# Dilated-attention pair: zero-padded per-head value and query tiles, so score and output matmuls use the full 128-row, 128-column array

A Trainium2 kernel in Tile, reviewed for correctness before it was run.

## The reference

~~~python
import math
import jax, jax.numpy as jnp
from jax import lax
import numpy as np
D_MODEL = 2048
BATCH = 1
SEQ = 512
DEPTH = 1
N_MIXERS = 4
MIX_WIDTH = D_MODEL
GROUP_W = MIX_WIDTH // N_MIXERS
S5_CH_PER_GROUP = 16
S5_GROUPS = GROUP_W // S5_CH_PER_GROUP
S5_STATE = 64
S5_DT_MIN = 0.001
S5_DT_MAX = 0.1
POOL_WINDOWS = (2, 4, 8, 16)
POOL_CH = GROUP_W // len(POOL_WINDOWS)
CONV_WIDTH = 31
ATT_HEADS = 8
ATT_HEAD_DIM = GROUP_W // ATT_HEADS
DILATED_PATTERNS = ((128, 1), (512, 4), (2048, 16))
ATT_BLOCK = 128
REL_BUCKETS = 32
REL_MAX_DIST = 2048
MEM_LEN = 256
X_HEADS = 4
X_HEAD_DIM = 128
X_WIDTH = X_HEADS * X_HEAD_DIM
D_FF = 4 * D_MODEL
NORM_EPS = 1e-6
NEG_INF = -1e30
IN_WIDTH = GROUP_W + GROUP_W + 2 * GROUP_W + 3 * GROUP_W
kernel_name = 'hymba_style_multimixer_trunk'
F32 = jnp.float32
def rmsnorm(x, g):
    xf = x.astype(F32)
    y = xf * lax.rsqrt(jnp.mean(xf * xf, axis=-1, keepdims=True) + NORM_EPS)
    return (y * g.astype(F32)).astype(x.dtype)
def layernorm(x, g, b):
    xf = x.astype(F32)
    xc = xf - jnp.mean(xf, axis=-1, keepdims=True)
    y = xc * lax.rsqrt(jnp.mean(xc * xc, axis=-1, keepdims=True) + NORM_EPS)
    return (y * g.astype(F32) + b.astype(F32)).astype(x.dtype)
def group_rmsnorm(y, g, out_dtype):
    Bsz, L, _ = y.shape
    yf = y.astype(F32).reshape(Bsz, L, N_MIXERS, GROUP_W)
    yf = yf * lax.rsqrt(jnp.mean(yf * yf, axis=-1, keepdims=True) + NORM_EPS)
    return (yf.reshape(Bsz, L, MIX_WIDTH) * g.astype(F32)).astype(out_dtype)
def _cmul(ar, ai, br, bi):
    return ar * br - ai * bi, ar * bi + ai * br
def s5_mixer(u, lam_re, lam_im, log_dt, b_re, b_im, c_re, c_im, d_skip, w_glu):
    Bsz, L, _ = u.shape
    uf = u.astype(F32).reshape(Bsz, L, S5_GROUPS, S5_CH_PER_GROUP)
    lr = lam_re.astype(F32)
    li = lam_im.astype(F32)
    dt = jnp.exp(log_dt.astype(F32))[:, None]
    mag = jnp.exp(lr * dt)
    ab_r, ab_i = mag * jnp.cos(li * dt), mag * jnp.sin(li * dt)
    den = lr * lr + li * li
    nr, ni = ab_r - 1.0, ab_i
    f_r = (nr * lr + ni * li) / den
    f_i = (ni * lr - nr * li) / den
    bb_r, bb_i = _cmul(f_r[..., None], f_i[..., None], b_re.astype(F32), b_im.astype(F32))
    bu_r = jnp.einsum('gnc,blgc->blgn', bb_r, uf)
    bu_i = jnp.einsum('gnc,blgc->blgn', bb_i, uf)
    a_r = jnp.broadcast_to(ab_r, bu_r.shape)
    a_i = jnp.broadcast_to(ab_i, bu_i.shape)
    def combine(e1, e2):
        a1r, a1i, b1r, b1i = e1
        a2r, a2i, b2r, b2i = e2
        ar, ai = _cmul(a2r, a2i, a1r, a1i)
        br, bi = _cmul(a2r, a2i, b1r, b1i)
        return ar, ai, br + b2r, bi + b2i
    _, _, xr, xi = lax.associative_scan(combine, (a_r, a_i, bu_r, bu_i), axis=1)
    y = jnp.einsum('gcn,blgn->blgc', c_re.astype(F32), xr) - jnp.einsum('gcn,blgn->blgc', c_im.astype(F32), xi)
    y = y.reshape(Bsz, L, GROUP_W) + d_skip.astype(F32) * uf.reshape(Bsz, L, GROUP_W)
    g = jax.nn.gelu(y)
    out = g * jax.nn.sigmoid(jnp.einsum('blc,cd->bld', g, w_glu.astype(F32)))
    return out.astype(u.dtype)
def pool_mixer(u, pool_w, pool_scale):
    Bsz, L, _ = u.shape
    uf = u.astype(F32).reshape(Bsz, L, len(POOL_WINDOWS), POOL_CH)
    cs = jnp.cumsum(uf, axis=1)
    t = jnp.arange(L)
    pooled = []
    for gi, w in enumerate(POOL_WINDOWS):
        c = cs[:, :, gi]
        shifted = jnp.pad(c, ((0, 0), (w, 0), (0, 0)))[:, :L]
        cnt = jnp.minimum(t + 1, w).astype(F32)[None, :, None]
        pooled.append((c - shifted) / cnt - uf[:, :, gi])
    p = jnp.stack(pooled, axis=2)
    y = jnp.einsum('blgc,gcd->blgd', p, pool_w.astype(F32)).reshape(Bsz, L, GROUP_W)
    return (y * pool_scale.astype(F32)).astype(u.dtype)
def conv_mixer(u, w_dw, b_dw, ln_g, ln_b, w_pw):
    val, gate = jnp.split(u, 2, axis=-1)
    h = val * jax.nn.sigmoid(gate)
    h = lax.conv_general_dilated(h, w_dw[:, None, :], window_strides=(1,),
                                 padding=((CONV_WIDTH - 1, 0),),
                                 dimension_numbers=('NWC', 'WIO', 'NWC'),
                                 feature_group_count=GROUP_W) + b_dw
    h = jax.nn.silu(layernorm(h, ln_g, ln_b))
    return jnp.einsum('blc,cd->bld', h, w_pw)
def _t5_bucket(dist):
    n = np.maximum(dist, 0)
    max_exact = REL_BUCKETS // 2
    large = max_exact + (np.log(np.maximum(n, 1) / max_exact) / np.log(REL_MAX_DIST / max_exact)
                         * (REL_BUCKETS - max_exact)).astype(np.int64)
    large = np.minimum(large, REL_BUCKETS - 1)
    return np.where(n < max_exact, n, large).astype(np.int32)
def _dilated_branch(q, k, v, rel_bias, window, dilation):
    Bsz, L, H, E = q.shape
    Ls = L // dilation
    nb = -(-Ls // ATT_BLOCK)
    pad = nb * ATT_BLOCK - Ls
    def to_sub(t):
        t = t.reshape(Bsz, Ls, dilation, H, E).transpose(0, 2, 3, 1, 4)
        return jnp.pad(t, ((0, 0), (0, 0), (0, 0), (0, pad), (0, 0)))
    def band(t):
        t = jnp.pad(t, ((0, 0), (0, 0), (0, 0), (ATT_BLOCK, 0), (0, 0)))
        t = t.reshape(Bsz, dilation, H, nb + 1, ATT_BLOCK, E)
        return jnp.concatenate([t[:, :, :, :-1], t[:, :, :, 1:]], axis=4)
    qb = to_sub(q).reshape(Bsz, dilation, H, nb, ATT_BLOCK, E)
    kb = band(to_sub(k))
    vb = band(to_sub(v))
    s = jnp.einsum('bdhnqe,bdhnke->bdhnqk', qb, kb, preferred_element_type=F32) * (E ** -0.5)
    a_idx = np.arange(ATT_BLOCK)[:, None]
    b_idx = np.arange(2 * ATT_BLOCK)[None, :]
    sub_dist = a_idx + ATT_BLOCK - b_idx
    key_idx = np.arange(nb)[:, None, None] * ATT_BLOCK - ATT_BLOCK + b_idx[None]
    valid = (sub_dist >= 0) & (sub_dist <= window // dilation) & (key_idx >= 0)
    bucket = _t5_bucket(sub_dist * dilation)
    bias = jnp.transpose(rel_bias[jnp.asarray(bucket)], (2, 0, 1)).astype(F32)
    s = s + bias[None, None, :, None]
    s = jnp.where(jnp.asarray(valid)[None, None, None], s, NEG_INF)
    m = jnp.max(s, axis=-1, keepdims=True)
    p = jnp.exp(s - m)
    den = jnp.sum(p, axis=-1, keepdims=True)
    o = jnp.einsum('bdhnqk,bdhnke->bdhnqe', p, vb.astype(F32)) / den
    lse = (m + jnp.log(den))[..., 0]
    o = o.reshape(Bsz, dilation, H, nb * ATT_BLOCK, E)[:, :, :, :Ls]
    o = o.transpose(0, 3, 1, 2, 4).reshape(Bsz, L, H, E)
    lse = lse.reshape(Bsz, dilation, H, nb * ATT_BLOCK)[:, :, :, :Ls]
    lse = lse.transpose(0, 3, 1, 2).reshape(Bsz, L, H)
    return o, lse
def dilated_attention(qkv, rel_bias):
    Bsz, L, _ = qkv.shape
    q, k, v = [t.reshape(Bsz, L, ATT_HEADS, ATT_HEAD_DIM) for t in jnp.split(qkv, 3, axis=-1)]
    outs, lses = [], []
    for window, dilation in DILATED_PATTERNS:
        o, lse = _dilated_branch(q, k, v, rel_bias, window, dilation)
        outs.append(o)
        lses.append(lse)
    wts = jax.nn.softmax(jnp.stack(lses, axis=0), axis=0)
    o = jnp.einsum('pblh,pblhe->blhe', wts, jnp.stack(outs, axis=0))
    return o.reshape(Bsz, L, GROUP_W).astype(qkv.dtype)
def cross_attention(h, mem_n, w_xq, w_xk, w_xv, w_xo):
    Bsz, L, _ = h.shape
    M = mem_n.shape[1]
    q = jnp.einsum('bld,de->ble', h, w_xq).reshape(Bsz, L, X_HEADS, X_HEAD_DIM)
    k = jnp.einsum('bmd,de->bme', mem_n, w_xk).reshape(Bsz, M, X_HEADS, X_HEAD_DIM)
    v = jnp.einsum('bmd,de->bme', mem_n, w_xv).reshape(Bsz, M, X_HEADS, X_HEAD_DIM)
    s = jnp.einsum('blhe,bmhe->bhlm', q, k, preferred_element_type=F32) * (X_HEAD_DIM ** -0.5)
    p = jax.nn.softmax(s, axis=-1)
    o = jnp.einsum('bhlm,bmhe->blhe', p, v.astype(F32)).reshape(Bsz, L, X_WIDTH).astype(h.dtype)
    return jnp.einsum('ble,ed->bld', o, w_xo)
def setup_inputs(seed: int = 0) -> dict:
    key = jax.random.key(seed)
    ks = iter(jax.random.split(key, 48))
    def nrm(shape, scale):
        return jax.random.normal(next(ks), shape, F32) * scale
    def gain(shape):
        return 1.0 + nrm(shape, 0.02)
    x = nrm((BATCH, SEQ, D_MODEL), 1.0)
    mem = nrm((BATCH, MEM_LEN, D_MODEL), 1.0)
    rel_bias = nrm((REL_BUCKETS, ATT_HEADS), 0.2)
    mem_norm_g = gain((D_MODEL,))
    norm_mix_g = gain((DEPTH, D_MODEL))
    w_in = nrm((DEPTH, D_MODEL, IN_WIDTH), D_MODEL ** -0.5)
    s5_lam_re = -0.5 * jnp.exp(nrm((DEPTH, S5_GROUPS, S5_STATE), 0.02))
    s5_lam_im = math.pi * jnp.arange(S5_STATE, dtype=F32) + nrm((DEPTH, S5_GROUPS, S5_STATE), 0.02)
    s5_log_dt = jax.random.uniform(next(ks), (DEPTH, S5_GROUPS), F32,
                                   math.log(S5_DT_MIN), math.log(S5_DT_MAX))
    s5_b_re = nrm((DEPTH, S5_GROUPS, S5_STATE, S5_CH_PER_GROUP), (2 * S5_CH_PER_GROUP) ** -0.5)
    s5_b_im = nrm((DEPTH, S5_GROUPS, S5_STATE, S5_CH_PER_GROUP), (2 * S5_CH_PER_GROUP) ** -0.5)
    s5_c_re = nrm((DEPTH, S5_GROUPS, S5_CH_PER_GROUP, S5_STATE), 0.5)
    s5_c_im = nrm((DEPTH, S5_GROUPS, S5_CH_PER_GROUP, S5_STATE), 0.5)
    s5_d = nrm((DEPTH, GROUP_W), 1.0)
    s5_w_glu = nrm((DEPTH, GROUP_W, GROUP_W), GROUP_W ** -0.5)
    pool_w = nrm((DEPTH, len(POOL_WINDOWS), POOL_CH, POOL_CH), POOL_CH ** -0.5)
    pool_scale = gain((DEPTH, GROUP_W))
    conv_w_dw = nrm((DEPTH, CONV_WIDTH, GROUP_W), CONV_WIDTH ** -0.5)
    conv_b_dw = nrm((DEPTH, GROUP_W), 0.02)
    conv_ln_g = gain((DEPTH, GROUP_W))
    conv_ln_b = nrm((DEPTH, GROUP_W), 0.02)
    conv_w_pw = nrm((DEPTH, GROUP_W, GROUP_W), GROUP_W ** -0.5)
    grp_norm_g = gain((DEPTH, MIX_WIDTH))
    w_out = nrm((DEPTH, MIX_WIDTH, D_MODEL), MIX_WIDTH ** -0.5)
    norm_x_g = gain((DEPTH, D_MODEL))
    w_xq = nrm((DEPTH, D_MODEL, X_WIDTH), D_MODEL ** -0.5)
    w_xk = nrm((DEPTH, D_MODEL, X_WIDTH), D_MODEL ** -0.5)
    w_xv = nrm((DEPTH, D_MODEL, X_WIDTH), D_MODEL ** -0.5)
    w_xo = nrm((DEPTH, X_WIDTH, D_MODEL), X_WIDTH ** -0.5)
    norm_mlp_g = gain((DEPTH, D_MODEL))
    w_up = nrm((DEPTH, D_MODEL, D_FF), D_MODEL ** -0.5)
    w_down = nrm((DEPTH, D_FF, D_MODEL), D_FF ** -0.5)
    norm_final_g = gain((D_MODEL,))
    return {'x': x, 'mem': mem, 'rel_bias': rel_bias, 'mem_norm_g': mem_norm_g,
            'norm_mix_g': norm_mix_g, 'w_in': w_in,
            's5_lam_re': s5_lam_re, 's5_lam_im': s5_lam_im, 's5_log_dt': s5_log_dt,
            's5_b_re': s5_b_re, 's5_b_im': s5_b_im, 's5_c_re': s5_c_re, 's5_c_im': s5_c_im,
            's5_d': s5_d, 's5_w_glu': s5_w_glu,
            'pool_w': pool_w, 'pool_scale': pool_scale,
            'conv_w_dw': conv_w_dw, 'conv_b_dw': conv_b_dw, 'conv_ln_g': conv_ln_g,
            'conv_ln_b': conv_ln_b, 'conv_w_pw': conv_w_pw,
            'grp_norm_g': grp_norm_g, 'w_out': w_out,
            'norm_x_g': norm_x_g, 'w_xq': w_xq, 'w_xk': w_xk, 'w_xv': w_xv, 'w_xo': w_xo,
            'norm_mlp_g': norm_mlp_g, 'w_up': w_up, 'w_down': w_down,
            'norm_final_g': norm_final_g}
def reference(x, mem, rel_bias, mem_norm_g, norm_mix_g, w_in,
              s5_lam_re, s5_lam_im, s5_log_dt, s5_b_re, s5_b_im, s5_c_re, s5_c_im, s5_d, s5_w_glu,
              pool_w, pool_scale, conv_w_dw, conv_b_dw, conv_ln_g, conv_ln_b, conv_w_pw,
              grp_norm_g, w_out, norm_x_g, w_xq, w_xk, w_xv, w_xo,
              norm_mlp_g, w_up, w_down, norm_final_g):
    mem_n = rmsnorm(mem, mem_norm_g)
    h = x
    for l in range(DEPTH):
        xn = rmsnorm(h, norm_mix_g[l])
        proj = jnp.einsum('bld,dc->blc', xn, w_in[l])
        u_a, u_b, u_c, qkv = jnp.split(proj, [GROUP_W, 2 * GROUP_W, 4 * GROUP_W], axis=-1)
        y_a = s5_mixer(u_a, s5_lam_re[l], s5_lam_im[l], s5_log_dt[l], s5_b_re[l], s5_b_im[l],
                       s5_c_re[l], s5_c_im[l], s5_d[l], s5_w_glu[l])
        y_b = pool_mixer(u_b, pool_w[l], pool_scale[l])
        y_c = conv_mixer(u_c, conv_w_dw[l], conv_b_dw[l], conv_ln_g[l], conv_ln_b[l], conv_w_pw[l])
        y_d = dilated_attention(qkv, rel_bias)
        y = group_rmsnorm(jnp.concatenate([y_a, y_b, y_c, y_d], axis=-1), grp_norm_g[l], h.dtype)
        h = h + jnp.einsum('blc,cd->bld', y, w_out[l])
        h = h + cross_attention(rmsnorm(h, norm_x_g[l]), mem_n, w_xq[l], w_xk[l], w_xv[l], w_xo[l])
        hn = rmsnorm(h, norm_mlp_g[l])
        h = h + jnp.einsum('blf,fd->bld', jnp.square(jax.nn.relu(jnp.einsum('bld,df->blf', hn, w_up[l]))), w_down[l])
    return rmsnorm(h, norm_final_g)
_drawn_inputs = setup_inputs
def setup_inputs(seed=0):
    import zlib
    import numpy as np
    out = dict(_drawn_inputs(seed))
    spreads = {}
    factors = {'mem_norm_g': 8.0,
     'norm_mix_g': 3.051,
     's5_lam_re': 54.832,
     'pool_scale': 7.466,
     'conv_b_dw': 4.042,
     'conv_ln_g': 6.698,
     'conv_ln_b': 7.899,
     'grp_norm_g': 3.834,
     'norm_x_g': 8.0,
     'norm_mlp_g': 10.499,
     'norm_final_g': 7.582}
    for name, (base, spread) in spreads.items():
        noise = np.random.default_rng([zlib.crc32(name.encode()), seed]).standard_normal(out[name].shape)
        drawn = base * np.exp(spread * noise) if base else spread * noise
        out[name] = __import__('jax').numpy.asarray(drawn.astype(out[name].dtype))
    for name, factor in factors.items():
        out[name] = (out[name] * factor).astype(out[name].dtype)
    return out
~~~

## The kernel before

This version passed the check below.

Parts that the change does not touch are left out, as marked.

~~~python
import math
from contextlib import ExitStack
import numpy as np
import concourse.bass as bass
import concourse.tile as tile
from concourse import mybir
from concourse._compat import with_exitstack
from concourse.masks import make_identity
F32 = mybir.dt.float32
F32R = mybir.dt.float32r
I32 = mybir.dt.int32
AF = mybir.ActivationFunctionType
OP = mybir.AluOpType
AX = mybir.AxisListType
PSUM = bass.MemoryType.PSUM
DRAM = bass.MemoryType.DRAM
P = 128
L = 512
D = 2048
KT = D // P
GW = 512
NG = 4
EPS = 1e-6
NEG = -1e30
HEADS = 8
MEM = 256
XH = 4
DFF = 8192
FC = 8
TAPS = 31
WINS = (2, 4, 8, 16)
PAD = 32
VEC = {}
# ... lines 34 to 39 left out
NVEC = _n
SIN_C = [(-1.0) ** k * math.pi ** (2 * k + 1) / math.factorial(2 * k + 1) for k in range(8)]
COS_C = [(-1.0) ** k * math.pi ** (2 * k) / math.factorial(2 * k) for k in range(9)]
EXP_C = [1.0 / math.factorial(k) for k in range(9)]
TWO_PI = 6.283185
# ... lines 45 to 48 left out
def trunk(ctx, tc, A, out):
    nc = tc.nc
    V, S, T, G, Q = nc.vector, nc.scalar, nc.tensor, nc.gpsimd, nc.sync
    URGENT = 100000
    def urgent():
        return tc.high_priority(offset=URGENT)
    def pool(name, bufs=1, **kw):
        return ctx.enter_context(tc.tile_pool(name=name, bufs=bufs, **kw))
    cp = pool("consts")
    wa = ExitStack()
    wp = wa.enter_context(tc.tile_pool(name="weights", bufs=1))
    ap = wa.enter_context(tc.tile_pool(name="acts", bufs=1))
    ps = pool("psum", space=PSUM)
    dr = pool("dram", space=DRAM)
    vec = cp.tile([P, NVEC], F32, name="vec")
# ... lines 64 to 68 left out
    ident = cp.tile([P, P], F32, name="ident")
    make_identity(nc, ident)
    ones = cp.tile([P, P], F32, name="ones")
    G.memset(ones, 1.0)
    cols = cp.tile([P, 4], F32, name="cols")
    for i, v in enumerate((math.pi / 2, -math.pi / 2, -0.25, -0.5)):
        G.memset(cols[:, i:i + 1], v)
    with tc.high_priority(offset=2 * URGENT):
        S.activation(ones[:, :1], ones[:, :1], AF.Copy)
    half_pi, m_half_pi, m_quarter, m_half = (cols[:, i:i + 1] for i in range(4))
    def psum_mm():
        t = ps.tile([P, L], F32, name="mm", bufs=3)
        return t
    def psum_two():
        return [ps.tile([P, L], F32, name="two", bufs=2) for _ in range(2)]
    def psum_acc():
        t = ps.tile([P, L], F32, name="acc", bufs=1)
        return t
    def psum_sm():
        t = ps.tile([P, L], F32, name="sm", bufs=2)
        return t
    def wload(w, kk):
        n = len(kk) * P
        with urgent():
            wr = wp.tile([P, 1024], F32, name="wr", bufs=2)
            r = wr[:, :n]
            i = 0
            while i < len(kk):
                j = i
                while j + 1 < len(kk) and kk[j + 1] == kk[j] + 1:
                    j += 1
                Q.dma_start(r[:, i * P:(j + 1) * P], w[:, kk[i]:kk[j] + 1].rearrange("p k m -> p (k m)"))
                i = j + 1
            wh = wp.tile([P, 1024], F32R, name="wh", bufs=3)
            wl = wp.tile([P, 1024], F32R, name="wl", bufs=3)
            h, l = wh[:, :n], wl[:, :n]
            S.activation(h, r, AF.Copy)
            V.tensor_tensor(l, r, h.bitcast(F32), op=OP.subtract)
        return h, l
    def mm3(o, wh, wl, xh, xl, start, stop):
        T.matmul(o, wh, xh, start=start, stop=False)
        T.matmul(o, wh, xl, start=False, stop=False)
        T.matmul(o, wl, xh, start=False, stop=stop)
    def gemm(o, w, ks, xh, xl, first=True, last=True, unit=8, pre=None):
        for u in range(0, len(ks), unit):
            kk = ks[u:u + unit]
            h, l = pre if pre and u == 0 else wload(w, kk)
            for i, k in enumerate(kk):
                mm3(o, h[:, i * P:(i + 1) * P], l[:, i * P:(i + 1) * P], xh[k], xl[k],
                    first and u + i == 0, last and u + i == len(ks) - 1)
    def split(src, hname, lname, p, shape, bufs=None):
        kw = {} if bufs is None else {"bufs": bufs}
        h = p.tile(shape, F32R, name=hname, **kw)
        l = p.tile(shape, F32R, name=lname, **kw)
        S.activation(h, src, AF.Copy)
        V.tensor_tensor(l, src, h.bitcast(F32), op=OP.subtract)
        return h, l
    def split_g(src, h, l, g):
        S.activation(h, src, AF.Copy, scale=g)
        V.scalar_tensor_tensor(l, src, g, h.bitcast(F32), op0=OP.mult, op1=OP.subtract)
    def rsqrt(dst, src, scale, eps):
        n = src.shape[1]
        v = cp.tile([P, 4], F32, name="rq_v", bufs=2)
        b = cp.tile([P, 4], I32, name="rq_b", bufs=2)
        t = cp.tile([P, 4], F32, name="rq_t", bufs=2)
        y = cp.tile([P, 4], F32, name="rq_y", bufs=2)
# ... lines 135 to 147 left out
    def col_sums(sq, alloc):
        c = alloc()
        for b in range(4):
            T.matmul(c[:, b:b + 1], sq[:, b * P:(b + 1) * P], ones[:, 0:1], start=True, stop=True)
        return c[:, :4]
    def sumsq(tiles):
        acc = cp.tile([P, L], F32, name="sqa", bufs=2)
        for i, t in enumerate(tiles):
            if i == 0:
                S.activation(acc, t, AF.Square)
            else:
                sq = cp.tile([P, L], F32, name="sqt")
# ... lines 160 to 162 left out
    def rs_cols(sq, scale, eps, post=None, alloc=psum_sm):
        c = col_sums(sq, alloc)
        rs = cp.tile([P, 4], F32, name="rs4", bufs=2)
# ... lines 166 to 175 left out
    pl = lc.enter_context(tc.tile_pool(name="conv", bufs=1, side="left", reuse_waits="tile"))
    rc = ExitStack()
    pa = rc.enter_context(tc.tile_pool(name="s5", bufs=1, side="right", reuse_waits="tile"))
    raw_n = [0]
    def raw():
        n = ("sA", "sA", "sB", "ss", "ss")[raw_n[0] % 5]
        raw_n[0] += 1
        t = pa.tile([P, 1024], F32, name=n, bufs=1 if n == "sB" else 2)
        return t
    sp_n = [0]
    scr = pa.tile([P, 1024], F32, name="scr")
# ... lines 187 to 209 left out
    with tc.high_priority(offset=50000):
# ... lines 211 to 214 left out
        mag = pa.tile([P, 16], F32, name="mag")
# ... lines 216 to 223 left out
        thi = pa.tile([P, 16], F32R, name="thi")
        S.activation(thi, fr0, AF.Copy)
        th_h = thi.bitcast(F32)
        th_l = sp()
# ... lines 228 to 251 left out
        craw = pa.tile([P, 16, 2, 16], F32, name="t1")
        Q.dma_start(craw, A["s5_c"])
        cpr = pa.tile([P, 16, 2, 16], F32, name="cpr")
        ctmp = pa.tile([P, 16, 16], F32, name="cs", bufs=2)
# ... lines 256 to 264 left out
        for j in range(4):
            cb = pa.tile([P, 2, P], F32, name=f"cb{j}")
            G.memset(cb, 0.0)
            cbuf.append(cb)
        rot = []
        for n, step, nm in ((16, 32, "rot_a"), (32, 1, "rot_b")):
            it = pa.tile([P, 32], F32, name="it")
            G.iota(it[:, :n], pattern=[[step, n]], base=0, channel_multiplier=0, allow_small_or_imprecise_dtypes=True)
            f = pa.tile([P, 16, n], F32, name=nm)
            k = pa.tile([P, 16, 32], I32, name="t1")
            q = pa.tile([P, 16, 32], F32, name="t2")
# ... lines 276 to 283 left out
            V.tensor_tensor(f, f, k, op=OP.subtract)
            rot.append(f)
    XH_ = [None] * KT
    XL_ = [None] * KT
    def act_tiles(k):
        h = ap.tile([P, L], F32R, name=f"ah{k}")
        l = ap.tile([P, L], F32R, name=f"al{k}")
        return h, l
    rsx = cp.tile([P, L], F32, name="rsx")
    w_first = wload(A["w_in"][0], list(range(8)))
    with urgent():
# ... lines 295 to 300 left out
        sx = cp.tile([P, 8], F32, name="sx")
# ... lines 302 to 305 left out
        ssx = cp.tile([P, 4], F32, name="ssx")
        V.reduce_sum(ssx, sx.rearrange("p (a b) -> p a b", b=2), axis=AX.X)
        rx4 = cp.tile([P, 4], F32, name="rx4")
        rsqrt(rx4, ssx, 1.0 / D, EPS)
        pb = psum_sm()
        row_bcast(rx4, pb)
        S.activation(rsx, pb, AF.Copy)
    def proj(ct, o=None):
        if o is None:
# ... lines 315 to 318 left out
    YH, YL = [None] * KT, [None] * KT
    def norm_sums(tiles, pre=1.0, alloc=psum_sm):
        return rs_cols(sumsq(tiles), pre * pre / GW, EPS, None if pre == 1.0 else pre, alloc)
    def norm_apply(g, tiles, rs, spill=False, alloc=psum_sm):
        o = alloc()
        row_bcast(rs, o)
        for i, t in enumerate(tiles):
            k = 4 * g + i
            V.tensor_tensor(t, t, o, op=OP.mult)
            if spill:
                d = dr.tile([P, L], F32, name=f"yn{k}")
# ... lines 330 to 336 left out
    def s5_in(c):
        o = proj(c, psum_acc() if c == 0 else None)
        with urgent():
            u = pa.tile([P, L], F32, name="s5u", bufs=2)
# ... lines 341 to 345 left out
    with urgent():
        b4, b4h, b4l = raw(), raw(), raw()
        Q.dma_start(b4, A["s5_b"])
        b4h = b4h.bitcast(F32R)
        S.activation(b4h, b4, AF.Copy)
        V.tensor_tensor(b4l.bitcast(F32R), b4, b4h.bitcast(F32), op=OP.subtract)
        for i, t in enumerate((b4h.bitcast(F32), b4l)):
            d = dr.tile([P, 1024], F32, name=f"b4d{i}")
            G.dma_start(d, t)
            b4d.append(d)
    def s5_load(s):
        b96 = pa.tile([96, 2 * P], F32R, name="b96", bufs=2)
        u96 = pa.tile([96, L], F32R, name="u96", bufs=2)
        sl = slice(32 * (s % 4), 32 * (s % 4) + 32)
        for i in range(3):
            d = slice(32 * i, 32 * i + 32)
            Q.dma_start(b96.bitcast(F32)[d], b4d[i % 2][sl, 256 * (s // 4):256 * (s // 4) + 256])
            Q.dma_start(u96.bitcast(F32)[d], us5[s // 4, i // 2].bitcast(F32)[sl])
        bu = psum_two()
        for r in range(2):
            T.matmul(bu[r], b96[:, r * P:(r + 1) * P], u96, start=True, stop=True)
        st[s, "bu"] = bu
    def s5_trig(s):
        fr = pa.tile([P, L], F32, name="t1")
        g2 = pa.tile([P, L], F32, name="t2")
# ... lines 371 to 374 left out
        ss = pa.tile([P, 2, L], F32, name="ss", bufs=2)
# ... lines 376 to 379 left out
        cs = pa.tile([P, L], F32, name="cs", bufs=2)
        S.activation(cs, fr, AF.Sin, bias=m_half_pi, scale=TWO_PI)
        st[s, "ss"], st[s, "cs"] = ss, cs
    def s5_in_rot(s):
        ss, bu = st[s, "ss"], st[s, "bu"]
        b = pa.tile([P, 2, L], F32, name="sB")
# ... lines 386 to 388 left out
    def s5_scan(s):
        ss, cs, bu, b = (st[s, k] for k in ("ss", "cs", "bu", "b"))
        a = pa.tile([P, 2, L], F32, name="sA", bufs=2)
# ... lines 392 to 407 left out
    def s5_out(s):
# ... lines 409 to 414 left out
        for hf in range(2):
            sl = slice(64 * hf, 64 * hf + 64)
            o = cb[sl, :, 32 * j + 16 * hf:32 * j + 16 * hf + 16]
            S.activation(o, cpr[sl, s], AF.Copy)
        for r in range(2):
            T.matmul(yps, cb[:, r], a[:, r], start=j == 0 and r == 0, stop=j == 3 and r == 1)
        if j == 3:
            c = s // 4
            y = pl.tile([P, L], F32, name=f"ya{c}")
# ... lines 424 to 428 left out
    def s5_glu():
        gh, gl = [], []
        for c in range(0, 4, 2):
            h = pa.tile([P, 2, L], F32R, name="sA", bufs=2)
            l = pa.tile([P, 2, L], F32R, name="ss", bufs=2)
            for i in range(2):
                S.activation(h[:, i], ya[c + i], AF.Copy)
                V.tensor_tensor(l[:, i], ya[c + i], h[:, i].bitcast(F32), op=OP.subtract)
                gh.append(h[:, i])
                gl.append(l[:, i])
        for c in range(4):
            o = psum_mm()
            gemm(o, A["s5_w_glu"][c], list(range(4)), gh, gl)
            t = pa.tile([P, L], F32, name="t1" if c % 2 else "t2")
            S.activation(t, o, AF.Tanh, scale=0.5)
            V.scalar_tensor_tensor(ya[c], t, 1.0, ya[c], op0=OP.add, op1=OP.mult)
        norm_apply(0, ya, norm_sums(ya, 0.5), True)
    wdw = cp.tile([P, 4 * TAPS], F32, name="wdw")
    V.tensor_scalar(wdw, vc("w_dw", 0, 4 * TAPS), 0.5, None, op0=OP.mult)
    hc = [None] * 4
    hps = {}
    def conv_in(c):
        o = proj(12 + c)
        with urgent():
            gt = pl.tile([P, L], F32, name="gt")
# ... lines 454 to 456 left out
        with urgent():
            vt = pl.tile([P, L], F32, name="vt")
            V.tensor_tensor(vt, o, rsx, op=OP.mult)
            hp = pl.tile([P, L + PAD], F32, name="pad", bufs=4)
# ... lines 461 to 463 left out
    def conv_dw(cs):
        for c in cs:
            hc[c] = pl.tile([P, L], F32, name=f"hc{c}")
        for j in range(TAPS):
            o = PAD - TAPS + 1 + j
            for c in cs:
                w = wdw[:, c * TAPS + j:c * TAPS + j + 1]
                if j == 0:
                    V.tensor_scalar(hc[c], hps[c][:, o:o + L], w, vc("b_dw", c), op0=OP.mult, op1=OP.add)
                else:
                    V.scalar_tensor_tensor(hc[c], hps[c][:, o:o + L], w, hc[c], op0=OP.mult, op1=OP.add)
    sh_, sl_ = [], []
    def conv_ln():
        s = cp.tile([P, L], F32, name="sqa", bufs=2)
        V.tensor_tensor(s, hc[0], hc[1], op=OP.add)
        V.tensor_tensor(s, s, hc[2], op=OP.add)
        V.tensor_tensor(s, s, hc[3], op=OP.add)
        m = psum_mm()
        T.matmul(m, ones, s, start=True, stop=True)
        for c in range(4):
            V.scalar_tensor_tensor(hc[c], m, -1.0 / GW, hc[c], op0=OP.mult, op1=OP.add)
        o = rs_psum(sumsq(hc), 1.0 / GW, EPS, alloc=psum_mm)
        for c in range(4):
            t = hc[c]
            V.tensor_tensor(t, t, o, op=OP.mult)
            S.activation(t, t, AF.Silu, bias=vc("ln_b", c), scale=vc("ln_g", c))
            h, l = act_tiles(12 + c)
            S.activation(h, t, AF.Copy)
            V.tensor_tensor(l, t, h.bitcast(F32), op=OP.subtract)
            sh_.append(h)
            sl_.append(l)
    yc = []
    def conv_out():
        for c in range(4):
            o = psum_mm()
            gemm(o, A["conv_w_pw"][c], list(range(4)), sh_, sl_)
            t = pl.tile([P, L], F32, name=f"hc{c}")
            S.activation(t, o, AF.Copy)
            yc.append(t)
    yb = []
    def pool_group(g):
        w = WINS[g]
        o = proj(4 + g)
        with urgent():
            u = pl.tile([P, L + PAD], F32, name="pad", bufs=4)
            G.memset(u[:, :PAD], 0.0)
            V.tensor_tensor(u[:, PAD:], o, rsx, op=OP.mult)
        cur, sh, k = u, 1, 0
        while sh < w:
            nxt = pl.tile([P, L + PAD], F32, name="vt" if k % 2 else "gt")
            if sh * 2 < w:
                G.memset(nxt[:, :PAD], 0.0)
            V.tensor_tensor(nxt[:, PAD:], cur[:, PAD:], cur[:, PAD - sh:PAD - sh + L], op=OP.add)
            cur = nxt
            sh *= 2
            k += 1
        V.tensor_tensor(cur[:, PAD:PAD + 16], cur[:, PAD:PAD + 16], vc("corr", 16 * g, 16), op=OP.mult)
        V.scalar_tensor_tensor(cur[:, PAD:], cur[:, PAD:], 1.0 / w, u[:, PAD:], op0=OP.mult, op1=OP.subtract)
        h, l = split(cur[:, PAD:], "pad", "pad", pl, [P, L], bufs=4)
        o2 = psum_sm()
        mm3(o2, wph[:, g], wpl[:, g], h, l, True, True)
        y = pl.tile([P, L], F32, name=f"hc{g}")
        S.activation(y, o2, AF.Copy, scale=vc("pool_s", g))
        yb.append(y)
    def pool_weights():
        wpr = raw()
        Q.dma_start(wpr[:, :L], A["pool_w"])
        h = cp.tile([P, 4, P], F32R, name="wph")
        l = cp.tile([P, 4, P], F32R, name="wpl")
        r = wpr[:, :L].rearrange("p (g m) -> p g m", g=4)
        S.activation(h, r, AF.Copy)
        V.tensor_tensor(l, r, h.bitcast(F32), op=OP.subtract)
        return h, l
    wph, wpl = pool_weights()
    qkv_d = {}
    def qkv(ct):
        o = proj(16 + ct)
        with urgent():
            t = pl.tile([P, L], F32, name="ev")
            if ct < 4:
                V.scalar_tensor_tensor(t, o, -0.125, rsx, op0=OP.mult, op1=OP.mult)
            else:
                V.tensor_tensor(t, o, rsx, op=OP.mult)
            d = dr.tile([P, L], F32, name=f"qkv{ct}")
            G.dma_start(d, t)
        qkv_d[ct] = d
    relp = pa.tile([P, 8], F32, name="relp")
    Q.dma_start(relp, A["rel_bias"])
    oh = pa.tile([P, 640], F32, name="ss", bufs=2)
    Q.dma_start(oh, A["onehot"])
    lgn = pa.tile([8, 640], F32, name="scr")
    Q.dma_start(lgn, A["logn"])
    rb = psum_two()
    for c0, c1 in ((0, 512), (512, 640)):
        T.matmul(rb[c0 // 512][:8, :c1 - c0], relp, oh[:, c0:c1], start=True, stop=True)
    rv = pa.tile([8, 640], F32, name="sB")
    V.scalar_tensor_tensor(rv[:, :512], rb[0][:8], -1.0, lgn[:, :512], op0=OP.mult, op1=OP.subtract)
    V.scalar_tensor_tensor(rv[:, 512:], rb[1][:8, :128], -1.0, lgn[:, 512:], op0=OP.mult, op1=OP.subtract)
    rvd = dr.tile([8, 640], F32, name="rvd")
    Q.dma_start(rvd, rv)
    skew = dr.tile([8, P, 640], F32, name="skew")
    for h in range(8):
        Q.dma_start(skew[h], rvd[h:h + 1].to_broadcast([P, 640]))
    rsm = cp.tile([P, MEM], F32, name="rsm")
    def mem_norm():
        sm = cp.tile([P, 8], F32, name="sm_")
        for i in range(8):
            t = pl.tile([P, L], F32, name="gt" if i % 2 else "vt")
            Q.dma_start(t, A["memtok"][i // 4, :, (i % 4) * L:(i % 4 + 1) * L])
            S.activation(t, t, AF.Square, accum_out=sm[:, i:i + 1])
        ssm = cp.tile([P, 2], F32, name="ssm")
        V.reduce_sum(ssm, sm.rearrange("p (a b) -> p a b", b=4), axis=AX.X)
        rm2 = cp.tile([P, 2], F32, name="rm2")
        rsqrt(rm2, ssm, 1.0 / D, EPS)
        pm = psum_sm()
        row_bcast(rm2, pm, MEM)
        S.activation(rsm, pm[:, :MEM], AF.Copy)
    s5_in(0)
    for g in range(4):
        pool_group(g)
    norm_apply(1, yb, norm_sums(yb), True)
    mem_norm()
    s5_in(1)
    for c in (8, 9, 10, 11, 0, 4):
        qkv(c)
    s5_in(2)
    for c in (1, 5, 2, 6):
        qkv(c)
    s5_in(3)
    for c in range(4):
        conv_in(c)
    with tc.manual_schedule(engines={mybir.EngineType.DVE}):
        with tc.high_priority(offset=50000):
            s5_trig(0)
            s5_load(0)
            s5_trig(1)
            s5_in_rot(0)
            for s in range(16):
                s5_scan(s)
                if s < 14:
                    s5_trig(s + 2)
                if s < 15:
                    s5_in_rot(s + 1)
                if s % 4 == 0 and s:
                    s5_gelu(s // 4 - 1)
                s5_out(s)
            s5_gelu(3)
        conv_dw((0, 1))
        conv_dw((2, 3))
    with tc.high_priority(offset=50000):
        s5_glu()
    for c in (3, 7):
        qkv(c)
    rc.close()
    hx = ExitStack()
    hp_ = hx.enter_context(tc.tile_pool(name="h", bufs=1, side="right", reuse_waits="tile"))
    hres = []
    for c in range(KT):
        t = hp_.tile([P, L], F32, name=f"h{c}")
        Q.dma_start(t, A["xT"][:, c])
        hres.append(t)
    def y_load(k):
        t = pl.tile([P, L], F32, name=("gt", "vt")[k % 2])
        (G if k < 4 else Q).dma_start(t, yn_d[k])
        YH[k], YL[k] = act_tiles(k)
        split_g(t, YH[k], YL[k], vc("grp_g", k))
    def wout(ks, cs=range(KT)):
        for c in cs:
            o = psum_mm()
            gemm(o, A["w_out"][c], ks, YH, YL)
            with urgent():
                V.tensor_tensor(hres[c], o, hres[c], op=OP.add)
    with tc.high_priority(offset=50000):
        for i in range(4, 8):
            y_load(i)
    sb = ExitStack()
    pb_ = sb.enter_context(tc.tile_pool(name="attn", bufs=1, side="left", reuse_waits="tile"))
    yd = []
    def attn_pair(c):
        vt = pb_.tile([P, L], F32, name="vraw")
        Q.dma_start(vt, qkv_d[8 + c])
        vp = psum_sm()
        for b in range(4):
            T.transpose(vp[:, b * P:(b + 1) * P], vt[:, b * P:(b + 1) * P], ident)
        v = pb_.tile([P, L], F32, name="v", bufs=2)
        S.activation(v, vp, AF.Copy)
        k = ap.tile([P, L], F32, name=f"ah{8 + c % 2}")
        Q.dma_start(k, qkv_d[4 + c])
        q = ap.tile([P, L], F32, name=f"ah{10 + c % 2}")
        Q.dma_start(q, qkv_d[c])
        y = pl.tile([P, L], F32, name=f"ya{c}")
        yd.append(y)
        hs = [slice(64 * hd, 64 * hd + 64) for hd in range(2)]
        tb, mx, dn, pr = [], [], [], {}
        for hd in range(2):
            t = pb_.tile([P, L], F32, name="tb", bufs=2)
            Q.dma_start(t, bass.AP(tensor=skew.tensor, offset=skew.offset + (2 * c + hd) * P * 640 + 127,
                                   ap=[[639, P], [1, L]]))
            tb.append(t)
            mx.append(pb_.tile([P, 4], F32, name="mx", bufs=2))
            dn.append(pb_.tile([P, 4], F32, name="dn", bufs=2))
        for grp in ((0, 1), (2,), (3,)):
            sc = psum_two()
            outs = {}
            for a in grp:
                n = P * (a + 1)
                for hd in range(2):
                    o = sc[hd][:, P:n + P] if a == 1 else sc[hd][:, :n]
                    T.matmul(o, q[hs[hd], a * P:(a + 1) * P], k[hs[hd], :n], start=True, stop=True)
                    outs[a, hd] = o
            for hd in range(2):
                for a in grp:
                    n = P * (a + 1)
                    p = pb_.tile([P, n], F32, name=f"p{a}", bufs=2)
                    V.tensor_tensor_reduce(p, outs[a, hd], tb[hd][:, L - n:], 1.0, -NEG, op0=OP.add, op1=OP.min,
                                           accum_out=mx[hd][:, a:a + 1])
                    pr[hd, a] = p
            for hd in range(2):
                for a in grp:
                    S.activation(pr[hd, a], pr[hd, a], AF.Exp, bias=mx[hd][:, a:a + 1], scale=-1.0,
                                 accum_out=dn[hd][:, a:a + 1])
            for hd in range(2):
                for a in grp:
                    V.reciprocal(dn[hd][:, a:a + 1], dn[hd][:, a:a + 1])
                    S.activation(pr[hd, a], pr[hd, a], AF.Copy, scale=dn[hd][:, a:a + 1])
        o = psum_acc()
        for kb in range(4):
            n = P * (4 - kb)
            ph = []
            for hd in range(2):
                pt = psum_sm()
                for a in range(kb, 4):
                    T.transpose(pt[:, (a - kb) * P:(a - kb + 1) * P], pr[hd, a][:, kb * P:(kb + 1) * P], ident)
                t = pb_.tile([P, L], F32, name="pt", bufs=3)
                S.activation(t[:, :n], pt[:, :n], AF.Copy)
                ph.append(t)
            for hd in range(2):
                T.matmul(o[hs[hd], kb * P:], v[:, kb * P + 64 * hd:kb * P + 64 * hd + 64], ph[hd][:, :n],
                         start=kb == 0, stop=kb == 3)
        S.activation(y, o, AF.Copy)
    with tc.high_priority(offset=50000):
        for c in range(4):
            attn_pair(c)
    wout(list(range(4, 8)))
    with tc.high_priority(offset=50000):
        for i in range(4):
            y_load(i)
    wout(list(range(4)), range(10))
    with tc.high_priority(offset=50000):
        conv_ln()
    wout(list(range(4)), range(10, KT))
    with tc.high_priority(offset=50000):
        conv_out()
    sb.close()
    sc_ = ExitStack()
    pc = sc_.enter_context(tc.tile_pool(name="stage_c", bufs=1, side="right", reuse_waits="tile"))
    raw_s = ExitStack()
    pr_ = raw_s.enter_context(tc.tile_pool(name="mem_raw", bufs=1, side="left", reuse_waits="tile"))
    mh, ml = [], []
    with tc.high_priority(offset=20000):
        for k in range(0, KT, 4):
            wr = pr_.tile([P, 1024], F32, name="raw", bufs=3)
            Q.dma_start(wr, A["memT"][:, k:k + 4].rearrange("p k n -> p (k n)"))
            for i in range(0, 4, 2):
                h, l = act_tiles((k + i) // 2)
                for j in range(2):
                    sl = slice(j * MEM, (j + 1) * MEM)
                    split_g(wr[:, (i + j) * MEM:(i + j + 1) * MEM], h[:, sl], l[:, sl], vc("mem_g", k + i + j))
                    mh.append(h[:, sl])
                    ml.append(l[:, sl])
    KH, KL, VH, VL = [], [], [], []
    def mem_k(c):
        o = psum_mm()
        gemm(o[:, :MEM], A["w_xk"][c], list(range(KT)), mh, ml)
        t = pc.tile([P, MEM], F32, name="kvt", bufs=2)
        V.tensor_tensor(t, o[:, :MEM], rsm, op=OP.mult)
        h, l = split(t, f"kh{c}", f"kl{c}", pc, [P, MEM])
        KH.append(h)
        KL.append(l)
    def mem_v(c):
        o = psum_mm()
        gemm(o[:, :MEM], A["w_xv"][c], list(range(KT)), mh, ml)
        t = pc.tile([P, MEM], F32, name="kvt", bufs=2)
        V.tensor_tensor(t, o[:, :MEM], rsm, op=OP.mult)
        vp = psum_sm()
        for b in range(2):
            T.transpose(vp[:, b * P:(b + 1) * P], t[:, b * P:(b + 1) * P], ident)
        h, l = split(vp[:, :MEM], f"vh{c}", f"vl{c}", pc, [P, MEM])
        VH.append(h)
        VL.append(l)
    mem_k(0)
    rs_c = norm_sums(yc)
    mem_k(1)
    mem_k(2)
    norm_apply(2, yc, rs_c)
    mem_k(3)
    rs_d = norm_sums(yd)
    mem_v(0)
    mem_v(1)
    norm_apply(3, yd, rs_d)
    mem_v(2)
    mem_v(3)
    wout(list(range(8, 12)))
    wout(list(range(12, 16)))
    raw_s.close()
    lc.close()
    pq = sc_.enter_context(tc.tile_pool(name="stage_q", bufs=1, side="left", reuse_waits="tile"))
    def h_split(g):
        for k in range(KT):
            XH_[k], XL_[k] = act_tiles(k)
            split_g(hres[k], XH_[k], XL_[k], vc(g, k))
    rsh = cp.tile([P, L], F32, name="rsx")
    with urgent():
        h_split("x_g")
        o = rs_psum(sumsq(hres), 1.0 / D, EPS)
        S.activation(rsh, o, AF.Copy)
    OH, OL = [], []
    for c in range(XH):
        o = psum_mm()
        gemm(o, A["w_xq"][c], list(range(KT)), XH_, XL_)
        qf = pq.tile([P, L], F32, name="qf")
        V.tensor_tensor(qf, o, rsh, op=OP.mult)
        qh, ql = split(qf, "qh", "ql", pq, [P, L], bufs=2)
        sc = psum_two()
        sc4 = [sc[a // 2][:, MEM * (a % 2):MEM * (a % 2) + MEM] for a in range(4)]
        for a in range(4):
            mm3(sc4[a], qh[:, a * P:(a + 1) * P], ql[:, a * P:(a + 1) * P], KH[c], KL[c], True, True)
        mx = pq.tile([P, 4], F32, name="mx", bufs=2)
        dn = pq.tile([P, 4], F32, name="dn", bufs=2)
        for i in range(2):
            V.reduce_max(mx[:, 2 * i:2 * i + 2], sc[i].rearrange("p (b m) -> p b m", b=2), axis=AX.X)
        V.tensor_scalar(mx, mx, -(128.0 ** -0.5), None, op0=OP.mult)
        pr = pq.tile([P, 4, MEM], F32, name="pr", bufs=2)
        for a in range(4):
            S.activation(pr[:, a], sc4[a], AF.Exp, bias=mx[:, a:a + 1], scale=128.0 ** -0.5,
                         accum_out=dn[:, a:a + 1])
        V.reciprocal(dn, dn)
        for a in range(4):
            V.tensor_scalar(pr[:, a], pr[:, a], dn[:, a:a + 1], None, op0=OP.mult)
        po = psum_acc()
        for m in range(2):
            pt = psum_sm()
            for a in range(4):
                T.transpose(pt[:, a * P:(a + 1) * P], pr[:, a, m * P:(m + 1) * P], ident)
            ph, pl = split(pt, "pth", "ptl", pq, [P, L], bufs=2)
            mm3(po, VH[c][:, m * P:(m + 1) * P], VL[c][:, m * P:(m + 1) * P], ph, pl, m == 0, m == 1)
        oh_, ol_ = split(po, f"oh{c}", f"ol{c}", pq, [P, L])
        OH.append(oh_)
        OL.append(ol_)
    for c in range(KT):
        o = psum_mm()
        gemm(o, A["w_xo"][c], list(range(4)), OH, OL)
        with urgent():
            V.tensor_tensor(hres[c], o, hres[c], op=OP.add)
    with urgent():
        h_split("mlp_g")
        o = rs_psum(sumsq(hres), 1.0 / D, EPS)
        rsh2 = cp.tile([P, L], F32, name="rsx")
        S.activation(rsh2, o, AF.Copy)
    sc_.close()
    zc = ExitStack()
    pz = zc.enter_context(tc.tile_pool(name="up", bufs=1, side="left", reuse_waits="tile"))
    xd = {(i, b): dr.tile([P, 1024], F32, name=f"xd{i}{b}") for i in (2, 3, 4, 7) for b in range(2)}
    def h_block(b, dn, j):
        o = psum_sm()
        for i in range(4):
            T.transpose(o[:, i * P:(i + 1) * P], hres[8 * dn + 4 * j + i][:, b * P:(b + 1) * P], ident)
        return o
    for j in range(2):
        sl = slice(j * L, (j + 1) * L)
        for b in range(2):
            xs = pz.tile([P, 8, 256], F32, name="z", bufs=2).rearrange("p a n -> p (a n)")
            x2, x3, x4, x7 = (xs[:, i * L:(i + 1) * L] for i in range(4))
            S.activation(x2, h_block(b, 0, j), AF.Copy)
            S.activation(x3, h_block(b, 1, j), AF.Copy, scale=-1.0)
            S.activation(x7, h_block(b + 2, 1, j), AF.Copy)
            V.tensor_tensor(x4, x7, h_block(b + 2, 0, j), op=OP.subtract)
            for i, x in ((2, x2), (3, x3), (4, x4), (7, x7)):
                Q.dma_start(xd[i, b][:, sl], x)
    hx.close()
    p2a = pool("down_a", side="right", reuse_waits="tile")
    ud = {}
    def up_pair(q, pr):
        z = pz.tile([P, 8, 256], F32, name="z", bufs=2)
        for i in range(2):
            o = psum_mm()
            gemm(o, A["w_up"][8 * q + 2 * pr + i], list(range(KT)), XH_, XL_)
            with urgent():
                r = pz.tile([P, L], F32, name="r", bufs=2)
                V.scalar_tensor_tensor(r, o, 0.0, rsh2, op0=OP.max, op1=OP.mult)
                S.activation(z[:, 1:3] if i else z[:, 0:8:7], r.rearrange("p (a b) -> p a b", a=2), AF.Square)
        with urgent():
            V.tensor_tensor(z[:, 3], z[:, 7], z[:, 2], op=OP.add)
            V.tensor_tensor(z[:, 4], z[:, 3], z[:, 0], op=OP.subtract)
            V.tensor_tensor(z[:, 5], z[:, 0], z[:, 7], op=OP.subtract)
            V.tensor_tensor(z[:, 6], z[:, 4], z[:, 1], op=OP.subtract)
            h, l = split(z[:, :7], "zh", "zl", pz, [P, 7, 256])
            for i, t in enumerate((h, l)):
                if pr == 0:
                    ud[q, i] = dr.tile([P, 7, 4, 256], F32, name=f"ud{q}{i}")
                G.dma_start(ud[q, i][:, :, pr], t.bitcast(F32))
    NC_ = DFF // P // FC
    for q in range(NC_):
        for pr in range(4):
            up_pair(q, pr)
    zc.close()
    wa.close()
    p2 = pool("down", side="left", reuse_waits="tile")
    acc, first = {}, {}
    def slot(p, name, shape, dt):
        if name in first:
            return first.pop(name)
        return p.tile(shape, dt, name=name)
    def hold(name, shape, dt):
        first[name] = p2.tile(shape, dt, name=name)
    ACC, RAW, UT, WT = [P, 2, 2, L], [P, 4, L], [P, 4, 256], [P, 2, L]
    for i in (3, 1, 6, 7):
        hold(f"x{i}", ACC, F32)
    for n in range(2, 5):
# ... lines 883 to 902 left out
    def u_load(q, idx):
# ... lines 904 to 906 left out
        for i in range(2):
            t = slot(p2 if n else p2a, f"u{n}{i}", UT, F32R)
            Q.dma_start(t.bitcast(F32), ud[q, i][:, idx])
            uu.append(t)
        return uu
    def w_tiles():
        n = ws[0] % 5
        ws[0] += 1
        return [slot(p2 if n > 1 else p2a, f"w2{c}{n}", WT, F32R) for c in "hl"]
    sets = [True]
    def down_product(q, idx, w, comb, acc_to, last=None):
        with urgent():
            uu = u_load(q, idx)
            wt = {}
            for j in range(2):
                for a in range(2):
# ... lines 923 to 925 left out
                    h, l = w_tiles()
                    S.activation(flat(h), flat(r[0]), AF.Copy)
                    V.tensor_tensor(flat(l), flat(r[0]), flat(h).bitcast(F32), op=OP.subtract)
                    wt[j, a] = h, l
        o = psum_two() + [psum_sm(), psum_sm()] if sets[0] else [psum_mm(), psum_mm(), psum_mm(), psum_acc()]
        sets[0] = not sets[0]
        def part(j, a, b):
            h, l = wt[j, a]
            for p in range(2):
                uh, ul = (t[:, 2 * a + p, b * P:(b + 1) * P] for t in uu)
                T.matmul(o[2 * j + b], uh, h[:, p], start=a == 0 and p == 0, stop=False)
                T.matmul(o[2 * j + b], uh, l[:, p], start=False, stop=False)
                T.matmul(o[2 * j + b], ul, h[:, p], start=False, stop=a == 1 and p == 1)
        def evict(j, b):
            with urgent():
                for i in acc_to:
                    x = acc[abs(i)][:, b, j]
                    if q == 0 and (i, 0) not in xd:
                        S.activation(x, o[2 * j + b], AF.Copy)
                    else:
                        V.tensor_tensor(x, x, o[2 * j + b], op=OP.add if i > 0 else OP.subtract)
# ... lines 947 to 964 left out
    def down_chunk(q):
        last = q == NC_ - 1
        with urgent():
            b22, b11, b12, b21 = [], [], [], []
            for b, i, k in ((b22, 1, 1), (b11, 0, 0), (b12, 0, 1), (b21, 1, 0)):
                for j in range(2):
                    t = raw2()
                    Q.dma_start(t, A["w_down"][q, i, k, :, j])
                    b.append(t)
        if q == 0:
            acc_tile(3, Q)
# ... lines 976 to 987 left out
        if last:
# ... lines 989 to 995 left out
            tail_sums(1, 0, 4)
            tail_rs(slice(2, 4))
            down_product(q, 1, b21, (), (2,), tail)
        else:
# ... lines 1000 to 1006 left out
    ssq = cp.tile([P, 4, 4], F32, name="sx")
    rf = cp.tile([P, 4], F32, name="rf")
    ss1 = cp.tile([P, 4], F32, name="ss1")
# ... lines 1010 to 1030 left out
    def tail(b):
        with urgent():
            for j in range(2):
                S.activation(fin["sq"][:, 1024:1024 + L], acc[2][:, b, j], AF.Square,
                             accum_out=ssq[:, b, 2 * j:2 * j + 1])
            tail_rs(slice(b, b + 1))
            tail_out(0, b, 0, 2)
            tail_out(0, b, 1, 3)
# ... lines 1039 to 1100 left out
def kernel(**inputs):
# ... lines 1102 to 1106 left out
    A = {k[3:]: nc.dram_tensor(k, a.shape, mybir.dt.from_np(a.dtype), kind="ExternalInput").ap()
         for k, a in arrays.items()}
    out = nc.dram_tensor("out", (L, D), F32, kind="ExternalOutput").ap()
    with _tile.TileContext(nc, schedule_with_timeline_sim=True) as tc:
        trunk(tc, A, out)
    r = _run(nc, [arrays], core_ids=[0])
# ... lines 1113 to 1115 left out
~~~

## The change

Each attention pair handles two heads of 64 channels. The change replaces 64-row and 64-column slices by full-width operands. Each head gets its own query tile with the other head's 64 partitions zeroed, and its own value tile with the other head's 64 columns zeroed. Scores then contract over all 128 partitions of `k`, and both heads accumulate into one whole `psum_acc` bank as a single group. The value padding is written only for the first pair, since later pairs rewrite the same columns.

~~~diff
--- before.py
+++ after.py
@@ -644,17 +644,26 @@
         Q.dma_start(vt, qkv_d[8 + c])
         vp = psum_sm()
         for b in range(4):
             T.transpose(vp[:, b * P:(b + 1) * P], vt[:, b * P:(b + 1) * P], ident)
-        v = pb_.tile([P, L], F32, name="v", bufs=2)
-        S.activation(v, vp, AF.Copy)
+        v = []
+        for hd in range(2):
+            vz = pb_.tile([P, 4, P], F32, name=f"v{hd}")
+            if c == 0:
+                G.memset(vz[:, :, 64 - 64 * hd:128 - 64 * hd], 0.0)
+            S.activation(vz[:, :, 64 * hd:64 * hd + 64], vp.rearrange("p (b m) -> p b m", b=4)[:, :, 64 * hd:64 * hd + 64],
+                         AF.Copy)
+            v.append(vz)
         k = ap.tile([P, L], F32, name=f"ah{8 + c % 2}")
         Q.dma_start(k, qkv_d[4 + c])
-        q = ap.tile([P, L], F32, name=f"ah{10 + c % 2}")
-        Q.dma_start(q, qkv_d[c])
+        q = []
+        for hd in range(2):
+            qz = ap.tile([P, L], F32, name=f"a{'hl'[hd]}{10 + c % 2}")
+            G.memset(qz[64 - 64 * hd:128 - 64 * hd], 0.0)
+            Q.dma_start(qz[64 * hd:64 * hd + 64], qkv_d[c][64 * hd:64 * hd + 64])
+            q.append(qz)
         y = pl.tile([P, L], F32, name=f"ya{c}")
         yd.append(y)
-        hs = [slice(64 * hd, 64 * hd + 64) for hd in range(2)]
         tb, mx, dn, pr = [], [], [], {}
         for hd in range(2):
             t = pb_.tile([P, L], F32, name="tb", bufs=2)
             Q.dma_start(t, bass.AP(tensor=skew.tensor, offset=skew.offset + (2 * c + hd) * P * 640 + 127,
@@ -668,9 +677,9 @@
             for a in grp:
                 n = P * (a + 1)
                 for hd in range(2):
                     o = sc[hd][:, P:n + P] if a == 1 else sc[hd][:, :n]
-                    T.matmul(o, q[hs[hd], a * P:(a + 1) * P], k[hs[hd], :n], start=True, stop=True)
+                    T.matmul(o, q[hd][:, a * P:(a + 1) * P], k[:, :n], start=True, stop=True)
                     outs[a, hd] = o
             for hd in range(2):
                 for a in grp:
                     n = P * (a + 1)
@@ -697,10 +706,9 @@
                 t = pb_.tile([P, L], F32, name="pt", bufs=3)
                 S.activation(t[:, :n], pt[:, :n], AF.Copy)
                 ph.append(t)
             for hd in range(2):
-                T.matmul(o[hs[hd], kb * P:], v[:, kb * P + 64 * hd:kb * P + 64 * hd + 64], ph[hd][:, :n],
-                         start=kb == 0, stop=kb == 3)
+                T.matmul(o[:, kb * P:], v[hd][:, kb], ph[hd][:, :n], start=kb == 0 and hd == 0, stop=kb == 3 and hd == 1)
         S.activation(y, o, AF.Copy)
     with tc.high_priority(offset=50000):
         for c in range(4):
             attn_pair(c)
~~~

## The check

The check is the build for the chip, then a run in the instruction-level simulator with its race detector on. The run must end, and the outputs must be finite and agree with the reference within bounds. The ways it can end:

A. it passes
B. a data race: two accesses to the same memory (SBUF, PSUM or DRAM) that nothing orders, a PSUM bank conflict among them
C. a semaphore race: a wait that different increments can meet, or an increment or clear that is not ordered with a wait and can change what the wait sees
D. deadlock or hang: instructions wait on each other for ever, whether the build finds the cycle, the simulator stops, or the run times out
E. NaN or inf turns up in an output or on the way
F. wrong values: finite, but they differ from the reference by more than the check allows
G. a read of memory that was never written or still holds another tile's data, or an access out of bounds
H. the build refuses the kernel: no space, an operand or instruction that the hardware rules do not allow, or a check of the builder such as low-precision accumulation
I. the chip stops the program with an error

## The review, before the run

**Least trusted place: the padding of `vz`.** `vz = pb_.tile([P, 4, P], F32, name=f"v{hd}")` runs inside `attn_pair`, so it makes a new tile for each of the four pairs. Pool `attn` has `bufs=1`, so all four tiles named `v0` take one slot in turn, and likewise `v1`.

The zero columns are written only under `if c == 0:`. The activation writes only `64 * hd:64 * hd + 64` of each 128-column block. The matmul reads the whole block through `v[hd][:, kb]`.

- Pair 0, `v0`: the memset covers columns 64..127 and the activation covers 0..63. Every byte read was written.
- Pair 1, `v0`: a new tile is written only in columns 0..63 of its four blocks. That is 256 of 512 floats per partition. The matmul at `kb=0, hd=0` reads columns 0..127, so 64 of its 128 stationary columns were never written by this tile.

Physically those bytes still hold pair 0's zeros, because nothing else uses the slot between the pairs. By ownership they belong to the released pair 0 tile, and the simulator refuses such a read. `cbuf` shows the sound form: each `cb` is allocated and cleared once, kept in a list, and that same tile is reused. Here the handle is not kept.

**Ordering of that slot.** Pair 1's activation is the first write of its `v0`, so it waits for the release after pair 0's last matmul on `v0`. Pair 0's memset precedes those matmuls. The stale read is therefore ordered, and no data race is expected there.

**Query tiles.** `G.memset(qz[64 - 64 * hd:128 - 64 * hd], 0.0)` runs on every pair, and the DMA fills the other half. All 128 partitions are written. The names are `ah10`, `al10`, `ah11`, `al11`. `XL_[10]` and `XL_[11]` are last read by the final `qkv` projections, and `YL[10]` and `YL[11]` come later in `norm_apply(2, ...)`. `y_load` uses 4..7 and then 0..3, and `conv_ln` uses 12..15, so there is no overlap.

**Scores.** `q[hd][:, a*P:(a+1)*P]` against `k[:, :n]` contracts 128 rows. The other head's rows multiply zero by finite keys. Output shapes and banks are unchanged. Each score block is one matmul, so a second `start=True` in the bank does not damage the first block.

**Output accumulation.** `o[:, kb * P:]` has 512 − 128·kb columns, equal to `n`. The only start is at `kb == 0 and hd == 0`, which covers all 512 columns and 128 partitions. The matmul at `kb=0, hd=1` finds the bits set and adds. Seven non-starting matmuls follow in program order on TensorE. With true zeros each head's half receives only its own sum.

**Space.** The old `v` took two slots of 2 KiB per partition. `v0` and `v1` take one slot of 2 KiB each. The `al10` and `al11` slots already exist.

**Deadlock.** `v0` going from two slots to one serialises pairs. Pair 1's `vp` takes a `psum_sm` slot only after all of pair 0's `pt` tiles were first written. Pair 0 can finish and release `v0`. No cycle was found.

**Build rules.** Memsets start at partition 0 or 64. The GpSimd memsets target SBUF only. The activation's input and output views are both `[128, 4, 64]`. `hs` has no remaining use in the function.

**Numerics.** Operands stay fp32 and the added terms are zeros. If stale bytes were readable, the values would be right, so wrong values are unlikely as the first failure.

Chances: A 7%, B 2%, C 1%, D 2%, E 3%, F 2%, G 80%, H 2%, I 1%.

Forecast: G

## The result

The version read memory that it had not written, or went out of bounds.

~~~text
RuntimeError: Attempt to read data for sbuf tensor v0_3590 (id: 573) accessed memory that's potentially conflicting with
  - v0_3452 (line 650, id: 544)
~~~

## The repair

A later version passed the same check. Against the failing version:

~~~diff
--- before.py
+++ after.py
@@ -633,29 +633,32 @@
             gemm(o, A["w_out"][c], ks, YH, YL)
             with urgent():
                 V.tensor_tensor(hres[c], o, hres[c], op=OP.add)
     with tc.high_priority(offset=50000):
         for i in range(4, 8):
             y_load(i)
     sb = ExitStack()
     pb_ = sb.enter_context(tc.tile_pool(name="attn", bufs=1, side="left", reuse_waits="tile"))
     yd = []
+    vzs = []
+    for i in range(4):
+        vz = pb_.tile([P, 4, P], F32, name=f"v{i}")
+        G.memset(vz, 0.0)
+        vzs.append(vz)
     def attn_pair(c):
         vt = pb_.tile([P, L], F32, name="vraw")
         Q.dma_start(vt, qkv_d[8 + c])
         vp = psum_sm()
         for b in range(4):
             T.transpose(vp[:, b * P:(b + 1) * P], vt[:, b * P:(b + 1) * P], ident)
         v = []
         for hd in range(2):
-            vz = pb_.tile([P, 4, P], F32, name=f"v{hd}")
-            if c == 0:
-                G.memset(vz[:, :, 64 - 64 * hd:128 - 64 * hd], 0.0)
+            vz = vzs[2 * (c % 2) + hd]
             S.activation(vz[:, :, 64 * hd:64 * hd + 64], vp.rearrange("p (b m) -> p b m", b=4)[:, :, 64 * hd:64 * hd + 64],
                          AF.Copy)
             v.append(vz)
         k = ap.tile([P, L], F32, name=f"ah{8 + c % 2}")
         Q.dma_start(k, qkv_d[4 + c])
         q = []
         for hd in range(2):
             qz = ap.tile([P, L], F32, name=f"a{'hl'[hd]}{10 + c % 2}")
             G.memset(qz[64 - 64 * hd:128 - 64 * hd], 0.0)
~~~

## Which parts matter

Each of these was run through the same check:

- only the part of the repair at lines 642 to 642 (from `def attn_pair(c):`) of the failing version: read memory that it had not written, or went out of bounds, as before

## Why

`attn_pair(c)` runs for c = 0, 1, 2, 3. Each call executes `vz = pb_.tile([P, 4, P], F32, name=f"v{hd}")`, which is line 650 of the failing version. Pool `attn` has `bufs=1`, so the four tiles named `v0` share one slot in turn, and so do the four named `v1`. Each call after the first makes new tiles in old places.

The zero half is written only under `if c == 0:`. The activation writes `vz[:, :, 64 * hd:64 * hd + 64]`, which is 4 × 64 = 256 of the 512 floats per partition. The output matmul takes `v[hd][:, kb]`, all 128 columns of a block.

- At c = 0, for `v0`, the memset writes columns 64..127 of each block and the activation writes 0..63. The reads are covered.
- From c = 1 on, the new `v0` has only columns 0..63 of each block written. The matmul also reads 64..127, which were last written through an earlier `v0` tile.

The simulator refuses most reads of bytes that still belong to an earlier tile. The message says this: a read of `v0_3590` meets memory of `v0_3452`, with line 650, the `tile` call, given beside it. The output matmul is the only reader of these tiles, so the refused read is there. The message names neither the bytes nor the trip. The columns follow from the code, and c = 1 is the first trip that can fail.

The repair has two halves:

- Ahead of `attn_pair`, it allocates four tiles `v0`..`v3` once, clears each with `G.memset(vz, 0.0)` and keeps them in `vzs`.
- Inside, `vz = vzs[2 * (c % 2) + hd]` replaces the `tile` call and the conditional memset.

The first half was run alone and failed as before. `attn_pair` still made its own half-written tiles, so clearing other tiles of the same name did not help. What removes the fault is that the matmul reads the very tile that was cleared. The second half needs `vzs`, so it cannot stand alone.

This is a cure. Each zero half now belongs to the tile that is read and stays written. For a given handle `hd` is the same on every use: `vzs[0]` and `vzs[2]` serve hd = 0, `vzs[1]` and `vzs[3]` serve hd = 1. The activation therefore always rewrites the same half and never touches the zeros.

Two choices are not needed for this fault as far as the code shows. Clearing the whole tile goes beyond the zero half. Four tiles in place of two restore two sets that alternate by `c % 2`. A smaller repair would delete `if c == 0:` so that every new tile gets its memset (not run).

The query tiles, the score matmuls and the single accumulation group are the same in the version that passed, so they are not at fault. The partial run's own message is not printed, so which tiles it named is not settled.

## On a chip

By the code, probably no harm: only `v0` tiles use the `v0` slot, none of them writes columns 64..127 after the first pair's memset, and the mirror holds for `v1`, so the old zeros would still be there. The checker objects because the new tile does not own those bytes; this rests on the printed code alone, and no run on a chip is shown.

## The review in hindsight

The forecast and the cause were right. The deciding step was to treat each call as a new tile and count its written bytes: "The activation writes only `64 * hd:64 * hd + 64` of each 128-column block", set against a matmul that reads the whole block. The review then kept two questions apart. The bytes would still physically be zero, so wrong values were unlikely, but they belonged to the released tile, so the read would be refused.

It also pointed to `cbuf` as the sound form, allocated once and kept in a list, which is the shape the repair took. Its clearances of the query tiles and of the single accumulation group are borne out, since those lines are unchanged in the version that passed.

## What to carry to other kernels

When a constant part of a buffer is written only on the first trip, check whether the tile is allocated inside the loop. A second `tile()` call with the same name is a new tile even when it gets the same slot, and it inherits nothing. Either keep one handle outside the loop, clear it once and check that no trip writes over the constant part, or write on every trip every byte that the trip reads. Clearing another tile of the same name beforehand did not help here, as the partial run showed.
